# A change to a kernel

A Trainium2 kernel in raw Bass. Each change is traced through the code before it is run; then its result is given, and at the end why.

## The inputs

From the reference program:

~~~python
D_MODEL = 1024
BATCH = 1
SEQ = 1024
DEPTH = 1
N_META = 16
CHUNK = 128
HGRN_HEADS = 4
HGRN_HEAD_DIM = 128
HGRN_WIDTH = HGRN_HEADS * HGRN_HEAD_DIM
CONV_GROUPS = 4
CONV_WIDTH_CH = 512
CONV_K = 3
MIX_WIDTH = HGRN_WIDTH + CONV_WIDTH_CH
IN_PROJ_WIDTH = 4 * HGRN_WIDTH + 3 * CONV_WIDTH_CH
N_EXPERTS = 64
TOP_K = 8
EXPERT_FF = 256
SHARED_FF = 256
ROUTED_SCALE = 2.5
EXPERT_BLOCK = 128
EPS = 1e-6
kernel_name = 'hymba_hgrn2_shortconv_moe'
_drawn_inputs = setup_inputs
def setup_inputs(seed: int = 0) -> dict:
    key = jax.random.key(seed)
    ks = jax.random.split(key, 20)
    nrm = jax.random.normal
    return {
        'x': nrm(ks[0], (BATCH, SEQ, D_MODEL), jnp.float32),
        'meta_tokens': nrm(ks[1], (N_META, D_MODEL), jnp.float32),
        'norm_mix_g': 1.0 + 0.02 * nrm(ks[2], (DEPTH, D_MODEL), jnp.float32),
        'w_in': nrm(ks[3], (DEPTH, D_MODEL, IN_PROJ_WIDTH), jnp.float32) * D_MODEL ** -0.5,
        'lb_table': 0.5 * nrm(ks[4], (DEPTH + 1, HGRN_WIDTH), jnp.float32),
        'hgrn_norm_g': 1.0 + 0.02 * nrm(ks[5], (DEPTH, HGRN_WIDTH), jnp.float32),
        'conv_w': nrm(ks[6], (DEPTH, CONV_K, CONV_WIDTH_CH), jnp.float32) * CONV_K ** -0.5,
        'conv_norm_g': 1.0 + 0.02 * nrm(ks[7], (DEPTH, CONV_WIDTH_CH), jnp.float32),
        'w_out': nrm(ks[8], (DEPTH, MIX_WIDTH, D_MODEL), jnp.float32) * MIX_WIDTH ** -0.5,
        'norm_ffn_g': 1.0 + 0.02 * nrm(ks[9], (DEPTH, D_MODEL), jnp.float32),
        'w_router': nrm(ks[10], (DEPTH, D_MODEL, N_EXPERTS), jnp.float32) * D_MODEL ** -0.5,
        'router_bias': 0.01 * nrm(ks[11], (DEPTH, N_EXPERTS), jnp.float32),
        'w_gate_e': nrm(ks[12], (DEPTH, N_EXPERTS, D_MODEL, EXPERT_FF), jnp.float32) * D_MODEL ** -0.5,
        'w_up_e': nrm(ks[13], (DEPTH, N_EXPERTS, D_MODEL, EXPERT_FF), jnp.float32) * D_MODEL ** -0.5,
        'w_down_e': nrm(ks[14], (DEPTH, N_EXPERTS, EXPERT_FF, D_MODEL), jnp.float32) * EXPERT_FF ** -0.5,
        'w_gate_s': nrm(ks[15], (DEPTH, D_MODEL, SHARED_FF), jnp.float32) * D_MODEL ** -0.5,
        'w_up_s': nrm(ks[16], (DEPTH, D_MODEL, SHARED_FF), jnp.float32) * D_MODEL ** -0.5,
        'w_down_s': nrm(ks[17], (DEPTH, SHARED_FF, D_MODEL), jnp.float32) * SHARED_FF ** -0.5,
        'norm_final_g': 1.0 + 0.02 * nrm(ks[18], (D_MODEL,), jnp.float32),
    }
def setup_inputs(seed=0):
    import zlib
    import numpy as np
    out = dict(_drawn_inputs(seed))
    spreads = {}
    factors = {}
    for name, (base, spread) in spreads.items():
        noise = np.random.default_rng([zlib.crc32(name.encode()), seed]).standard_normal(out[name].shape)
        drawn = base * np.exp(spread * noise) if base else spread * noise
        out[name] = __import__('jax').numpy.asarray(drawn.astype(out[name].dtype))
    for name, factor in factors.items():
        out[name] = (out[name] * factor).astype(out[name].dtype)
    return out
~~~

## The kernel

This version passes the check below. Parts that the changes do not touch are left out, as marked.

~~~python
import itertools
import concourse.bass as bass
from concourse import mybir
from contextlib import ExitStack
F32 = mybir.dt.float32
F32R = mybir.dt.float32r
I32 = mybir.dt.int32
ALU = mybir.AluOpType
ACT = mybir.ActivationFunctionType
P = 128
D = 1024
KT = D // P
T = 1024
TT = T // P
META = 16
ALL = META + T
HEADS = 4
# ... lines 18 to 22 left out
LEVELS = [64, 32, 16, 8, 4, 2, 1]
CAP = 160
# ... lines 25 to 31 left out
TABLE_ROWS = E_N * CHUNKS + 1
ROUTED_SCALE = 2.5
KEPT = 5
COL_Q, COL_F, COL_I, COL_GB, COL_CV = 0, HW, 2 * HW, 3 * HW, 5 * HW
Z_LOW = -80.0
class Chain:
    def __init__(self, engine, sem):
        self.engine, self.sem, self.base, self.k = engine, sem, 0, 0
    def __call__(self, ins):
        ins.then_inc(self.sem, 1)
        self.k += 1
        self.engine.wait_ge(self.sem, self.base + self.k)
    def enter(self, i, steps):
        self.start = self.base + self.k
        self.steps, self.base, self.k = steps, i * steps + self.start, 0
    def leave(self, turns):
        assert self.k == self.steps, (self.k, self.steps)
        self.base, self.k = self.start + turns * self.steps, 0
def bcast(ap, n):
    return ap.rearrange("p (a o) -> p a o", o=1).to_broadcast([ap.shape[0], ap.shape[1], n])
def shared(nc, tensors):
    with ExitStack() as ctx:
        return [ctx.enter_context(nc.sbuf_tensor(name, shape, F32R)) for name, shape in tensors]
def setup(nc, ctx, ins, K):
    def sb(name, shape, dt=F32):
        return ctx.enter_context(nc.sbuf_tensor(name, shape, dt))
    K.ident = sb("ident", [P, P])
    K.ones = sb("ones", [P, P])
    K.tab = sb("tables", [P, max((3 + RUNS) * ITEMS, 2 * HW)])
    K.idx = K.tab[:, 0:ITEMS].bitcast(I32)
    K.gate = [K.tab[:, (1 + k) * ITEMS:(2 + k) * ITEMS] for k in range(2)]
    K.quart = K.tab[:, 3 * ITEMS:(3 + RUNS) * ITEMS].bitcast(I32)
    K.expert = sb("expert", [1, ITEMS], I32)
    K.pairs = sb("pairs", [1, 1], I32)
    K.eps = sb("eps", [P, 1])
    (K.WF,) = shared(nc, (("wf_parts", [P, 4, D]),))
    K.wi = sb("wi", [P, KT, HW])
    slots = K.wi[:, :, :].rearrange("p t n -> p (t n)")
    K.XQ = [slots[:, i * RUNS * DQ:(i + 1) * RUNS * DQ] for i in (0, 2)]
    K.XS0 = slots[:, RUNS * DQ:2 * RUNS * DQ].rearrange("p (t c) -> p t c", t=KT)
    K.slot = [slots[:, i * D:i * D + D] for i in range(4)]
    (K.WQ,) = shared(nc, (("wq_parts", [P, 12, D]),))
    K.place = sb("place", [P, 2 * 3 * KT * FF])
    K.s_g = [ctx.enter_context(nc.semaphore(f"gathered{i}")) for i in range(2)]
# ... lines 76 to 82 stand in the diff
    def keep(name, shape, dt=F32):
        return ctx_out.enter_context(nc.sbuf_tensor(name, shape, dt))
    (WI0,) = shared(nc, (("wi_high", [P, KT, HW]),))
    K.G = keep("G", [P, HEADS, T])
    (WI1,) = shared(nc, (("wi_low", [P, KT, HW]),))
    K.QO = keep("QO", [P, HEADS, T])
    K.GL, K.QH = (w[:, :, :].rearrange("p t n -> p (t n)").rearrange("p (h t) -> p h t", h=HEADS) for w in (WI0, WI1))
    at = 2 * HEADS * ALL + 2 * D
    K.LO3 = K.WQ[:, :, :].rearrange("p k n -> p (k n)")[:, at:at + D]
    K.V = K.place[:, 0:HEADS * ALL].rearrange("p (c t) -> p c t", t=ALL)
    K.ng = keep("ng", [P, 2, HEADS])
    with ExitStack() as ctx:
        def sb(name, shape, dt=F32):
            return ctx.enter_context(nc.sbuf_tensor(name, shape, dt))
        def ps(name, shape):
            return ctx.enter_context(nc.psum_tensor(name, shape, F32))
        sem = lambda n: ctx.enter_context(nc.semaphore(n))
        VT = sb("VT", [P, TT, HW])
        VM = K.tab[0:META, 0:HW]
        FP = K.G[:, :, :].rearrange("p h t -> p (h t)").rearrange("p (c h t) -> p c h t", c=TT, h=HEADS)
        FM = sb("FM", [P, HEADS, META])
        xt = K.place[:, 0:(TT + 1) * D].rearrange("p (j n) -> p j n", n=D)
        junk = K.place[:, (TT + 1) * D:(TT + 2) * D]
        xs = [K.place[:, (TT + 2 + i) * D:(TT + 3 + i) * D] for i in range(2)]
        (XP,) = shared(nc, (("xn_parts", [P, 2, D]),))
        XN = sb("xn", [P, 2, D])
        xn = [XN[:, i, :].rearrange("p (t n) -> p t n", t=KT) for i in range(2)]
        ss = sb("ss", [P, TT + 1])
        rstd = sb("rstd", [P, TT + 2])
        gmix = sb("gmix", [P, KT])
        wi = K.wi
        spare = wi[:, :, :].rearrange("p t n -> p (t n)")
        WI = (WI0, WI1)
        def chunk(a):
            return a.rearrange("p (t n) -> p t n", t=KT)
        (WLO,) = shared(nc, (("w_low", [P, 2, D]),))
        WB = sb("wbuf", [P, 2, D])
        wbuf = [chunk(WB[:, i, :]) for i in range(2)]
# ... lines 121 to 124 left out
        masks = sb("masks", [P, len(LEVELS), HEADS * 64], mybir.dt.int16)
# ... lines 126 to 140 left out
        lbt = rest[:, 288:288 + 2 * HEADS].rearrange("p (k h) -> p k h", h=HEADS)
        Z, EZ, SG, KK, BB, QS, QE, DK, KE, KTS, VC, ST, SCT = (tile(k, n) for k, n in enumerate(names))
        LF = Z
        DD, WW = ([spare[:, 2 * D + HW * (2 * k + i):2 * D + HW * (2 * k + i + 1)].rearrange("p (h t) -> p h t", h=HEADS)
                   for i in range(2)] for k in range(2))
        blast = sb("blast", [P, HEADS])
        oml, lb = lbw[:, 3, :], lbw[:, 2, :]
        bank = [ps(f"bank{i}", [P, 512]) for i in range(2)]
        bankm = ps("bankm", [P, 512])
        sc = [ps(f"sc{i}", [P, HEADS * P]) for i in range(2)]
        kt_ps, o_ps, st_ps = ps("kt_ps", [P, HEADS, P]), ps("o_ps", [P, HEADS, P]), ps("st_ps", [P, HEADS, P])
        pt = [s[:, :].rearrange("p (a n) -> p a n", a=4) for s in sc] + [kt_ps, o_ps]
        s_x = [sem(f"x_in{j}") for j in range(4)]
        s_m, s_wi = sem("meta_and_gmix_in"), [sem(f"wi_in{i}") for i in range(2)]
        s_c0, s_c = sem("consts_cleared"), sem("consts_set")
        s_ss, s_rt, s_rs = sem("squares_summed"), sem("root"), sem("rstd_ready")
        s_xs, s_tr = sem("x_scaled"), sem("x_transposed")
        s_ev, s_hi, s_lo = sem("xT_stored"), sem("xT_high"), sem("xT_low")
        s_w = [sem(f"w_in{i}") for i in range(4)]
        s_mm, s_out = sem("projected"), sem("projection_stored")
        s_cst0, s_cst = sem("masks_cleared"), sem("masks_set")
        s_d, s_t = sem("dve_steps"), sem("turns")
        s_vec, s_conv = sem("vectors_in"), sem("conv_steps")
        s_lbx, s_lbe = sem("lb_shifted"), sem("lb_exp")
        s_wsh, s_wsl = sem("w_high"), sem("w_low")
        s_pw, s_ph, s_pl = [sem(f"late_w_in{i}") for i in range(2)], sem("late_w_high"), sem("late_w_low")
        s_ps = [sem(f"late_w_stored{i}") for i in range(2)]
        s_ez, s_zz, s_fv, s_lf = sem("exp_z"), sem("z_held"), sem("f_ready"), sem("log_f")
        s_cp = sem("chunk_copied")
        s_blank, s_blanks = sem("blank_rows"), sem("blank_rows_written")
        blank, fill = xs[0], xs[1][:, 0:2 * CAP].rearrange("p (c w) -> p c w", w=2)
        tbl_rows = tbl_d.rearrange("(i c) w -> i (c w)", c=CAP)
        s_ow, s_oh = sem("wo_chunk_in"), sem("wo_chunk_scaled_high")
        s_ol, s_ost = sem("wo_chunk_low"), sem("wo_chunk_stored")
        wo_raw, wo_hi, wo_lo = XN[:, 0, :], XP[:, 1, 0:HW], XP[:, 1, HW:2 * HW]
        s_dd, s_ww0, s_ww, s_s, s_p = sem("decay_logs"), sem("decays"), sem("factors"), sem("scores"), sem("scores_kept")
        s_de, s_ee = sem("end_logs"), sem("end_decays")
# ... lines 178 to 184 stand in the diff
        NI = KT // 2
        FQ = V_GROUPS + 5 * L1
        LATE = 4 * HEADS
        CONV = 22
        CUTS = (0, META + 3 * P, META + 6 * P, ALL)
        BLOCKS = [slice(a, b) for a, b in zip(CUTS, CUTS[1:])]
        AHEAD = (2 * KT, 3 * KT // 2)
# ... lines 192 to 197 stand in the diff
            return META if order[c] == TT else P
        def tokens_of(c):
            return slice(0, META) if order[c] == TT else slice(META + order[c] * P, META + order[c] * P + P)
        @block.sync
        def _(sp):
            def load_x(j):
                if j >= 4:
                    sp.wait_ge(s_x[j - 4], 16)
                sp.dma_start(xt[:, j, :], x[:, j, :]).then_inc(s_x[j % 4], 16)
            load_x(0)
            sp.dma_start(gmix[:, :], ins["norm_mix_g"].rearrange("l (p t) -> p (l t)", t=KT)).then_inc(s_m, 16)
            sp.dma_start(xt[0:META, TT, :], ins["meta_tokens"]).then_inc(s_m, 16)
            for k in range(2):
                sp.dma_start(K.wi[:, 4 * k:4 * k + 4, :], w_in[:, 4 * k:4 * k + 4, COL_I:COL_I + HW]).then_inc(s_wi[k], 16)
            for j in range(1, TT):
                load_x(j)
            for s, col in ((0, COL_F), (1, COL_Q)):
                sp.dma_start(wbuf[s], w_in[:, :, col:col + P]).then_inc(s_w[s], 16)
            sp.dma_start(cw[:, :, :].rearrange("p k h -> p (k h)"), ins["conv_w"].rearrange("l k (h p) -> p (l k h)", p=P),
                         allow_slow_non_contiguous=True).then_inc(s_vec, 16)
            for k, name in enumerate(("hgrn_norm_g", "conv_norm_g")):
                sp.dma_start(K.ng[:, k, :], ins[name].rearrange("l (h p) -> p (l h)", p=P),
                             allow_slow_non_contiguous=True).then_inc(s_vec, 16)
            sp.wait_ge(s_tr, TT + 1)
            sp.dma_start(lbt[:, :, :], ins["lb_table"].rearrange("l (h p) -> p l h", p=P),
                         allow_slow_non_contiguous=True).then_inc(s_vec, 16)
            sp.wait_ge(s_blank, 3)
            for a in range(0, TABLE_ROWS, P):
                n = min(P, TABLE_ROWS - a)
                sp.dma_start(tbl_rows[a:a + n, :], fill[0:n, :, :].rearrange("i c w -> i (c w)")).then_inc(s_blanks, 16)
            for a in range(T, T + CAP, P):
                n = min(P, T + CAP - a)
                sp.dma_start(xn2_d[a:a + n, :], blank[0:n, :]).then_inc(s_blanks, 16)
                sp.dma_start(acc_d[a:a + n, :], blank[0:n, :]).then_inc(s_blanks, 16)
            with sp.Fori(1, L1) as i:
                for s, col in ((0, COL_F), (1, COL_Q)):
                    sp.wait_ge(s_wsl, i * 2 + (NI + s - 1))
# ... lines 235 to 238 left out
            for c in range(HEADS):
# ... lines 240 to 242 left out
                for half in range(2):
                    cols = slice(HW * half, HW * half + HW)
                    sp.wait_ge(s_ol, 2 * c + half + 1)
                    sp.dma_start(K.wo_high_d[:, c, cols], wo_hi.bitcast(F32)).then_inc(s_ost, 16)
                    sp.dma_start(K.wo_low_d[:, c, cols], wo_lo.bitcast(F32)).then_inc(s_ost, 16)
            sp.wait_ge(s_ost, 32 + 64 * HEADS)
        @block.gpsimd
        def _(pool):
# ... lines 251 to 262 left out
            def store_late(h, k):
                pool.wait_ge(s_pl, h * 4 + (k + 1))
                pool.sem_inc(s_t, 1)
                pool.dma_start(parts_d[:, bass.ds(h * 4 + k, 1), :, :], duo[k % 2].rearrange("p (o k) n -> p o k n", o=1)) \
# ... lines 267 to 275 left out
            for l, half in enumerate(LEVELS):
# ... lines 277 to 287 left out
            def load_parts(h, k):
                pool.wait_ge(s_ps[k % 2], 16 * (2 * h + k // 2 + 1))
                if h or k >= 2:
                    pool.wait_ge(s_mm, FQ + 10 * h + (-2, 0, 3, 6)[k])
                to = (K.WF[:, 0:2, :], WLO[:, :, :])[k % 2]
                pool.dma_start(to, parts_d[:, h * 4 + k, :, :]).then_inc(s_w[2 + k % 2], 16)
# ... lines 294 to 299 left out
            pool.sem_inc(s_conv, CONV)
# ... lines 301 to 304 left out
            step = Chain(pool, s_conv)
            step.base = CONV
            for h in range(HEADS):
                stored = FQ + 10 * h
# ... lines 309 to 334 left out
                assert step.k == CONV * (h + 1)
        @block.tensor
        def _(pe):
# ... lines 338 to 350 left out
            def values(j):
# ... lines 352 to 364 left out
                last.then_inc(s_mm, 1)
            def project(s, out, cols, base):
# ... lines 367 to 369 left out
                last.then_inc(s_mm, 1)
# ... lines 371 to 387 left out
            def pieces(hh, r, first, last):
                i = hh * 2 + r
                base = hh * 10 + (FQ + 6 * r)
# ... lines 391 to 393 left out
                for s in range(2):
                    for b, (out, cols) in enumerate(parts):
                        for t in range(KT):
                            if first <= k and (last is None or k < last):
# ... lines 398 to 403 left out
                                if t == KT - 1:
                                    done.then_inc(s_mm, 1)
                                yield max(cols.stop - cols.start, 2 * P)
                            k += 1
            def turn(hh, r, ahead):
                i = hh * 2 + r
                NS = len(LEVELS) + 1
                def level(l):
# ... lines 412 to 417 left out
                    else:
                        half = LEVELS[l - 1]
                        pe.wait_ge(s_ww, i * len(LEVELS) + l)
# ... lines 421 to 427 left out
                if ahead:
# ... lines 429 to 475 left out
        @block.scalar
        def _(act):
# ... lines 478 to 494 left out
            def keep_values(j):
                act.wait_ge(s_mm, j + 1)
# ... lines 497 to 550 left out
            def store(base, k, out, src):
                act.wait_ge(s_mm, base + k)
# ... lines 553 to 571 left out
            def store_f(i, base):
                act.wait_ge(s_mm, base + 1)
                act.sem_inc(s_t, 1)
                last = act.copy(FM[:, bass.ds(i, 1), :], bankm[:, 0:META])
                for b in range(3):
                    src = part_bank(b)[:, META if b == 0 else 0:]
                    first, n = max(CUTS[b] - META, 0) // P, src.shape[1] // P
                    if b:
                        act.wait_ge(s_mm, base + 1 + b)
# ... lines 581 to 600 left out
            base = FQ - 5
# ... lines 602 to 617 left out
            store(FQ, 1, *group(0, 0, 0))
            act.copy(QS[:, :, :], K.QO[:, :, 0:P]).then_inc(s_cp, 1)
            act.wait_ge(s_vec, 64)
            def turn(h, r, ahead):
                i = h * 2 + r
                base = h * 10 + (FQ + 6 * r)
# ... lines 624 to 633 left out
                def decays(l):
                    act.wait_ge(s_dd, i * len(LEVELS) + l + 1)
                    if l >= 2:
                        act.wait_ge(s_s, i * (len(LEVELS) + 1) + l)
                    act.activation(WW[(l + 1) % 2][:, :, :], DD[l % 2][:, :, :], ACT.Exp).then_inc(s_ww0, 1)
                act.wait_ge(s_oev, i + 1)
# ... lines 640 to 651 left out
                if ahead:
# ... lines 653 to 667 left out
                if ahead:
                    log_f(P, i + 3)
                    act.wait_ge(s_conv, h * CONV + (CONV if r == 0 else 2 * CONV - 2))
                    act.sem_inc(s_t, 1)
                    store(base, 7 if r == 0 else 5, *group(h + r, 1 - r, 0))
                if ahead:
                    act.wait_ge(s_ww, (i + 1) * len(LEVELS))
# ... lines 675 to 678 left out
                act.copy(K.QO[:, :, bass.ds(i * P, P)], o_ps[:, :, :]).then_inc(s_oev, 1)
# ... lines 680 to 684 left out
        @block.vector
        def _(dve):
# ... lines 687 to 776 left out
            dve.wait_ge(s_out, FQ - 2)
            dve.wait_ge(s_cst, 1 + len(LEVELS))
# ... lines 779 to 795 left out
            dve.sem_inc(s_oev, 1)
# ... lines 797 to 802 left out
            def turn(i, ahead):
                NL = len(LEVELS)
                def logs(l):
                    half = LEVELS[l]
# ... lines 807 to 811 left out
                def factors(l):
                    half = LEVELS[l]
                    w0, w1 = halves(WW[(l + 1) % 2], half)
                    dve.wait_ge(s_ww0, i * NL + l + 1)
                    tt(w0, w0, halves(KK[:, :, :], half)[0], ALU.mult)
                    tt(w1, w1, halves(QS[:, :, :], half)[1], ALU.mult).then_inc(s_ww, 1)
                def keep_scores(l):
                    half = LEVELS[l]
                    dve.wait_ge(s_s, i * (NL + 1) + l + 2)
                    dve.sem_inc(s_t, 1)
                    _, late = halves(SCT[:, :, :], half)
                    bank_v = sc[(l + 1) % 2][:, 0:HEADS * 64].rearrange("p (b r) -> p b r", r=half)
                    mask_v = masks[:, l, :].rearrange("p (b r) -> p b r", r=half)
                    step(nc.vector.copy_predicated(late, mask_v, bank_v))
                    dve.sem_inc(s_p, 1)
                logs(0)
                end_log(P)
                logs(1)
                dve.wait_ge(s_cp, i + 1)
                dve.sem_inc(s_t, 1)
                factors(0)
                logs(2)
                dve.wait_ge(s_s, i * (NL + 1) + 1)
                step(tt(SCT[:, :, :], sc[0][:, :].rearrange("p (h t) -> p h t", h=HEADS),
                        K.ident[:, :].rearrange("p (o t) -> p o t", o=1).to_broadcast([P, HEADS, P]), ALU.mult))
                dve.sem_inc(s_p, 1)
                for l in range(1, NL):
                    factors(l)
                    if l + 2 < NL:
                        logs(l + 2)
                    keep_scores(l - 1)
                    if l == 2:
                        dve.wait_ge(s_ee, i + 2)
                        step(tt(KE[:, :, :], KK[:, :, :], DK[:, :, :], ALU.mult))
                        dve.sem_inc(s_ke, 1)
                    if l == NL - 1:
                        step(nc.vector.tensor_copy(blast[:, :].rearrange("p (h o) -> p h o", o=1), QE[:, :, P - 1:P]))
                        tt(QE[:, :, :], QE[:, :, :], QS[:, :, :], ALU.mult)
                    if ahead and l == 1:
                        clamp(P, FP[:, bass.ds(i + 1, 1), :, :].rearrange("p o h t -> p (o h) t"))
                    if ahead and l >= 3:
                        sigmoid(slice(l - 3, l - 2), P, i + 3)
                    if ahead and l == NL - 1:
                        gate(P)
                keep_scores(NL - 1)
# ... lines 857 to 862 stand in the diff
                    last = stt(ST[:, h, :], ST[:, h, :], blast[:, h:h + 1], st_ps[:, h, :], ALU.mult, ALU.add)
                step(last)
                dve.sem_inc(s_stk, 1)
            with dve.Fori(0, HEADS - 1) as h:
                step.enter(h, 40)
                for r in range(2):
                    turn(h * 2 + r, True)
            step.leave(HEADS - 1)
            for r in range(2):
                turn(2 * HEADS - 2 + r, r == 0)
def turn_rows(nc, XS, XQ):
    return nc.vector.transpose(XS.rearrange("p t (s j) -> p s t j", s=RUNS),
                               XQ.rearrange("p (s i t) -> p s t i", s=RUNS, t=KT))
def phase_out_route(nc, ins, K, block, xn2_d, acc_d, tbl_d):
    w_out = ins["w_out"].rearrange("l (c p) n -> p (l c) n", p=P)
    x = ins["x"].rearrange("b (j p) n -> p (b j) n", p=P)
    G, YC = K.G, K.V[:, :, META:ALL]
    with ExitStack() as ctx:
        def sb(name, shape, dt=F32):
            return ctx.enter_context(nc.sbuf_tensor(name, shape, dt))
        def ps(name, shape):
            return ctx.enter_context(nc.psum_tensor(name, shape, F32))
        sem = lambda n: ctx.enter_context(nc.semaphore(n))
        wo = sb("wo", [P, HEADS, D])
        WO = ctx.enter_context(nc.sbuf_tensor("wo_high", [P, HEADS, D], F32R))
        wds = K.SW[:, 4 * D:6 * D].rearrange("p (f n) -> p f n", f=2)
        gffn = K.SW[:, 6 * D:7 * D]
        H = [K.SW[:, 7 * D:8 * D], sb("H1", [P, D])[:, :]] + K.slot
        NH = len(H)
        wgs, wus = (K.SW[:, 2 * k * D:2 * (k + 1) * D].rearrange("p (t f) -> p t f", t=KT) for k in range(2))
        work = K.place[:, HEADS * ALL:2 * HEADS * ALL]
        R = [work[:, i * D:i * D + D].rearrange("p (h t) -> p h t", h=2 * HEADS) for i in range(2)]
        X2 = [work[:, (2 + i) * D:(3 + i) * D] for i in range(2)]
        sg = [K.place[:, 2 * HEADS * ALL + i * HW:2 * HEADS * ALL + i * HW + HW].rearrange("p (h t) -> p h t", h=HEADS)
              for i in range(2)]
        last_hs = K.place[:, 2 * HEADS * ALL + 2 * D:2 * HEADS * ALL + 2 * D + 2 * P]
        tail = K.place[:, 2 * HEADS * ALL + 3 * D:]
# ... lines 900 to 909 left out
        before = K.place[:, 5 * KT * FF:5 * KT * FF + P]
# ... lines 911 to 923 left out
        td = [ps(f"td{i}", [P, 4, P]) for i in range(2)]
        gub = ps("gub", [P, 4, P])
        sm = ps("sm", [P, 4 * E_N])
        s_w, s_ws = sem("router_in"), sem("shared_in")
        s_wo, s_c = [sem(f"wo_in{i}") for i in range(2)], sem("gffn_in")
        s_h = [sem(f"h_in{i}") for i in range(NH)]
        s_k0, s_k = sem("patterns_cleared"), sem("patterns_set")
        s_sig, s_ag = sem("sigmoids"), sem("slots_written")
        s_sq, s_ms, s_rt = sem("squares"), sem("mean_squares"), sem("roots")
        s_y, s_op, s_h2 = sem("mixed"), sem("out_projected"), sem("residual_added")
        s_s2, s_r2, s_x2 = sem("squares_summed2"), sem("root2"), sem("xn2_ready")
        s_t2, s_e2 = sem("xn2_turned"), sem("xn2_kept")
        s_xw = [sem(f"xn2_written{i}") for i in range(2)]
        s_lg, s_sc, s_mk, s_ga, s_rk, s_sl = (sem(n) for n in ("logits", "scores_r", "chosen", "gates_r", "ranks", "ranks_read"))
        s_pay, s_sca, s_ti = sem("payload"), sem("table_scattered"), sem("table_in")
        s_gu, s_sg, s_hs, s_yd, s_a = (sem(n) for n in ("shared_gate_up", "sig_shared", "hidden_shared", "shared_out", "acc_tile"))
        s_ao = K.s_ao
        s_route, s_turns = sem("all_chosen_rows_indices"), sem("counted_experts_turned")
        s_tx, s_pre = sem("rest_repeated"), sem("first_weights_in")
        s_d = sem("dve_steps2")
        s_wg, s_mx, s_mh = sem("wo_parts_in"), sem("gated_mixed"), sem("gated_high")
        K.s_tile_done = s_a
        xn2v = xn2_d[0:T, :].rearrange("(j p) n -> p j n", p=P)
        accv = acc_d[0:T, :].rearrange("(j p) n -> p j n", p=P)
        tbl_rows = tbl_d.rearrange("(i c) w -> i (c w)", c=CAP)
        N_SET = 5
        LAG = 3
        SLOT_TILES = (2, 3, 4, 5)
        SOON = (2, 3)
        K.rows_kept = 16 * (TT - len(SLOT_TILES))
        def xT_of(j):
            return K.xT[:, :, j % KEPT * P:j % KEPT * P + P]
        def low_of(h):
            return K.LO[:, h, :] if h < HEADS - 1 else K.LO3
        def gu_of(j):
            return ms[0] if j == TT - 2 else gub
        def hs_of(j):
# ... lines 961 to 973 stand in the diff
                sp.dma_start(H[j], x[:, j, :]).then_inc(s_h[j], 16)
            sp.dma_start(wgs, ins["w_gate_s"].rearrange("l (p t) n -> p (l t) n", t=KT)).then_inc(s_ws, 16)
            sp.dma_start(wus, ins["w_up_s"].rearrange("l (p t) n -> p (l t) n", t=KT)).then_inc(s_ws, 16)
            sp.dma_start(wds[:, :, :], ins["w_down_s"].rearrange("l (f p) n -> p (l f) n", p=P)).then_inc(s_ws, 16)
            def write_acc(j):
                sp.wait_ge(s_a, j + 1)
                sp.dma_start(accv[:, j, :], H[j % NH]).then_inc(s_ag if j in SLOT_TILES else s_ao, 16)
            for j in range(TT):
                if j >= 5:
                    write_acc(j - 5)
                    if j - 5 + NH < TT:
                        sp.wait_ge(s_ao, 16 * (j - 4))
                        sp.dma_start(H[j - 5], x[:, j - 5 + NH, :]).then_inc(s_h[j - 5], 16)
                sp.wait_ge(s_x2, j + 1)
                sp.dma_start(xn2v[:, j, :], X2[j % 2]).then_inc(s_xw[j % 2], 16)
            for k in range(2):
                sp.wait_ge(s_xw[k], 16 * (TT // 2))
            sp.wait_ge(s_t2, TT)
            for e in range(2):
                for k, src in enumerate(expert_weights(ins)[:3 - e]):
                    sp.dma_start(K.WR[e][k][:, :].rearrange("p (o t f) -> p o t f", o=1, t=src.shape[2]), src[:, e:e + 1, :, :]) \
                        .then_inc(s_pre, 16)
            for j in range(TT - 5, TT):
                write_acc(j)
# ... lines 998 to 1003 stand in the diff
            pool.iota(e0[:, :], [[CHUNKS * CAP, E_N]], base=1, channel_multiplier=0, allow_small_or_imprecise_dtypes=True).then_inc(s_k, 1)
            pool.iota(pidx[:, :], [[0, 1]], base=-E_N, channel_multiplier=1, allow_small_or_imprecise_dtypes=True).then_inc(s_k, 1)
            pool.iota(twos, [[2, 32]], base=1, channel_multiplier=0, allow_small_or_imprecise_dtypes=True).then_inc(s_k, 1)
            pool.iota(pay[:, :, :, 0], [[P, TT], [0, TOPK]], base=0, channel_multiplier=1,
                      allow_small_or_imprecise_dtypes=True).then_inc(s_k, 1)
            pool.wait_ge(s_k0, 3)
            pool.affine_select(out=before[:, :], in_=before[:, :], compare_op=ALU.is_gt, fill=0.0,
                               base=0, pattern=[[1, P]], channel_multiplier=-1).then_inc(s_k, 1)
            for j in range(TT):
                for k in range(TOPK):
                    pool.wait_ge(s_pay, j * TOPK + k + 1)
                    pool.indirect_dma_start(tbl_d, bass.IndirectOffsetOnAxis(ap=si[:, j * TOPK + k:j * TOPK + k + 1], axis=0),
                                            pay[:, j, k, :], None).then_inc(s_sca, 16)
            pool.wait_ge(s_route, 2)
            pool.wait_ge(s_sca, 16 * TT * TOPK)
            pool.indirect_dma_start(tbl.rearrange("i c w -> i (c w)"), None, tbl_rows,
                                    bass.IndirectOffsetOnAxis(ap=rowi[:, :], axis=0)).then_inc(s_ti, 16)
            pool.wait_ge(s_ag, 16 * len(SLOT_TILES))
            pool.wait_ge(s_route, 3)
            quarters_d = xn2_d.rearrange("r (b n) -> (r b) n", b=QUARTERS)
            for n in range(2):
                for s in range(RUNS):
                    pool.indirect_dma_start(K.XQ[n][:, s * DQ:(s + 1) * DQ], None, quarters_d,
                                            bass.IndirectOffsetOnAxis(ap=K.quart[:, n * RUNS + s:n * RUNS + s + 1], axis=0)).then_inc(K.s_g[n], 16)
            pool.wait_ge(s_ti, 16)
        @block.tensor
        def _(pe):
            done = {"turn": 0, "down": 0}
            def means(j):
                pe.wait_ge(s_sq, j + 1)
                if j:
                    pe.wait_ge(s_rt, j)
                for k in range(2):
                    last = pe.matmul(ms[k][:, :, :].rearrange("p h t -> p (h t)"), K.ones[:, :],
                                     R[j % 2][:, HEADS * k:HEADS * k + HEADS, :].rearrange("p h t -> p (h t)"), start=True, stop=True)
                last.then_inc(s_ms, 1)
            def project(j, half, part):
                pe.wait_ge(s_y, 2 * j + part + 1)
                if part == 0:
                    if j:
                        pe.wait_ge(s_h2, 2 * (j - 1) + half + 1)
                    else:
# ... lines 1046 to 1052 stand in the diff
                        pe.matmul(op[half][:, :], high, WO[:, h, cols], start=False, stop=False)
                        pe.matmul(op[half][:, :], high, low_of(h)[:, cols], start=False, stop=False)
                        last = pe.matmul(op[half][:, :], low, WO[:, h, cols], start=False, stop=(h == HEADS - 1))
                    else:
                        pe.matmul(op[half][:, :], YC[:, h, rows], wo[:, h, cols], start=(h == 0), stop=False)
                if part:
                    last.then_inc(s_op, 1)
            def turn(j):
                pe.wait_ge(s_x2, j + 1)
                if j:
                    pe.wait_ge(s_e2, j)
                if done["down"]:
                    pe.wait_ge(s_a, done["down"])
                rows = X2[j % 2].rearrange("p (k t) -> p t k", t=KT)
                for t in range(KT):
                    last = pe.transpose(td[t // 4][:, t % 4, :], rows[:, t, :], K.ident[:, :])
                last.then_inc(s_t2, 1)
                done["turn"] += 1
            def logits(j):
                if j == 0:
                    pe.wait_ge(s_w, 32)
                pe.wait_ge(s_e2, j + 1)
                if j:
                    pe.wait_ge(s_sl, j)
                for t in range(KT):
                    last = pe.matmul(sm[:, 0:E_N], xT_of(j)[:, t, :], wr[:, t, :], start=(t == 0), stop=(t == KT - 1))
                last.then_inc(s_lg, 1)
            def ranks(j):
                if j == 0:
                    pe.wait_ge(s_k, N_SET)
                pe.wait_ge(s_mk, j + 1)
                last = pe.matmul(sm[:, E_N:2 * E_N], before[:, :], MK[:, :], start=True, stop=(j == 0))
                if j:
                    last = pe.matmul(sm[:, E_N:2 * E_N], K.ones[:, :], MS[:, :], start=False, stop=True)
                last.then_inc(s_rk, 1)
            def hidden_free(j):
                if j == 0:
                    pe.wait_ge(s_ws, 48)
# ... lines 1091 to 1171 left out
        @block.scalar
        def _(act):
# ... lines 1174 to 1178 left out
            def roots(j):
                act.wait_ge(s_ms, j + 1)
                for k in range(2):
                    last = act.activation(R[j % 2][:, HEADS * k:HEADS * k + HEADS, :], ms[k][:, :, :], ACT.Sqrt,
                                          bias=K.eps[:, 0:1], scale=1.0 / P)
                last.then_inc(s_rt, 1)
            def keep(j):
                act.wait_ge(s_t2, j + 1)
                if j >= KEPT:
                    act.wait_ge(s_gu, j - KEPT + 1)
                for k in range(2):
                    last = act.copy(xT_of(j)[:, 4 * k:4 * k + 4, :], td[k][:, :, :])
                last.then_inc(s_e2, 1)
            def row_squares(j):
                if j:
                    act.wait_ge(s_s2, j)
                act.wait_ge(s_h2, 2 * j + 2)
                if j >= 2:
                    act.wait_ge(s_t2, j - 1)
                    act.wait_ge(s_xw[j % 2], 16 * (j // 2))
                act.activation(X2[j % 2], H[j % NH], ACT.Square, accum_out=sh[:, j:j + 1]).then_inc(s_s2, 1)
                act.wait_ge(s_s2, j + 1)
                act.activation(sh[:, TT + j:TT + j + 1], sh[:, j:j + 1], ACT.Sqrt, bias=K.eps[:, 0:1], scale=1.0 / D).then_inc(s_r2, 1)
            def score(j):
                act.wait_ge(s_lg, j + 1)
                if j:
                    act.wait_ge(s_ga, j)
                act.activation(SC[:, :], sm[:, 0:E_N], ACT.Sigmoid).then_inc(s_sc, 1)
            def shared_sigmoid(j):
                act.wait_ge(s_gu, j + 1)
                if j:
                    act.wait_ge(s_hs, j)
                act.activation(sgs[:, :, :], gu_of(j)[:, 0:2, :], ACT.Sigmoid).then_inc(s_sg, 1)
            def gate_sigmoid(j):
                if j >= 2:
                    act.wait_ge(s_y, 2 * j - 2)
                act.activation(sg[j % 2], G[:, :, j * P:j * P + P], ACT.Sigmoid).then_inc(s_sig, 1)
# ... lines 1216 to 1221 stand in the diff
            gate_sigmoid(1)
            squares(1)
            gated_high(0)
            roots(1)
            for j in range(TT):
                if j + 2 < TT:
                    squares(j + 2)
                    roots(j + 2)
                if j >= 1:
                    keep(j - 1)
                if j + 1 < TT:
                    gated_high(j + 1)
                row_squares(j)
                if j >= 1:
                    score(j - 1)
                if j >= LAG:
                    shared_sigmoid(j - LAG)
                if j + 2 < TT:
                    gate_sigmoid(j + 2)
            keep(TT - 1)
            score(TT - 1)
            for j in range(TT - LAG, TT):
                shared_sigmoid(j)
        @block.vector
        def _(dve):
            step = Chain(dve, s_d)
            tt, ts, stt = nc.vector.tensor_tensor, nc.vector.tensor_scalar, nc.vector.scalar_tensor_tensor
            def mix(j):
                dve.wait_ge(s_rt, j + 1)
                r, cols = R[j % 2], slice(j * P, j * P + P)
                conv, gated = r[:, HEADS:2 * HEADS, :], r[:, 0:HEADS, :]
                step(nc.vector.reciprocal(conv, conv))
                for h in range(HEADS):
                    last = stt(YC[:, h, cols], YC[:, h, cols], K.ng[:, 1, h:h + 1], conv[:, h, :], ALU.mult, ALU.mult)
                last.then_inc(s_y, 1)
                if j:
                    residual(j - 1, 0)
# ... lines 1259 to 1329 left out
            mix(0)
# ... lines 1331 to 1333 left out
            for j in range(TT):
                if j + 1 < TT:
                    mix(j + 1)
# ... lines 1337 to 1397 left out
def expert_weights(ins):
    return (ins["w_gate_e"].rearrange("l e (p t) f -> p (l e) t f", t=KT),
            ins["w_up_e"].rearrange("l e (p t) f -> p (l e) t f", t=KT),
            ins["w_down_e"].rearrange("l e (f p) n -> p (l e) f n", p=P))
def phase_experts(nc, ins, K, block, xn2_d, acc_d, out):
    weights = expert_weights(ins)
    WR = K.WR
    with ExitStack() as ctx:
        def sb(name, shape, dt=F32):
            return ctx.enter_context(nc.sbuf_tensor(name, shape, dt))
        def ps(name, shape):
            return ctx.enter_context(nc.psum_tensor(name, shape, F32))
        sem = lambda n: ctx.enter_context(nc.semaphore(n))
# ... lines 1411 to 1423 left out
        quarters_d = xn2_d.rearrange("r (b n) -> (r b) n", b=QUARTERS)
        acc_q = acc_d.rearrange("r (j n) -> (r j) n", j=QUARTERS)
# ... lines 1426 to 1443 left out
        accv = acc_d[0:T, :].rearrange("(j p) n -> p j n", p=P)
# ... lines 1445 to 1450 left out
        @block.sync
        def _(sp):
# ... lines 1453 to 1472 left out
            sp.dma_start(gf[:, :], ins["norm_final_g"].rearrange("(o n) -> o n", o=1).to_broadcast([P, D])).then_inc(s_gf, 16)
# ... lines 1474 to 1489 left out
        @block.gpsimd
        def _(pool):
# ... lines 1492 to 1508 left out
            def add_rows(n, q, ending):
# ... lines 1510 to 1518 left out
                pool.indirect_dma_start(acc_d, bass.IndirectOffsetOnAxis(ap=si[q][0][:, :], axis=0), YE[q][:, :], None,
# ... lines 1520 to 1523 left out
            def turn_(i, q, ahead):
                n = i * 2 + q
                if ahead >= 2:
                    gather(q, n + 4)
                add_rows(n, q, ahead < 2)
# ... lines 1529 to 1546 left out
        @block.tensor
        def _(pe):
# ... lines 1549 to 1579 left out
            def turn_(i, q, ahead):
                n = i * 2 + q
                if ahead >= 1:
# ... lines 1583 to 1598 left out
        @block.scalar
        def _(act):
# ... lines 1601 to 1626 left out
            def turn_(i, q, ahead):
                n = i * 2 + q
                if ahead >= 1:
                    high_down(q, n, i + 1)
                if ahead >= 1:
                    sigmoid(0, n + 1)
                if ahead >= 3:
                    gather_rows(q, n + 4, i * LANDED + 2 * LANDED)
                if ahead == 1:
                    high_down(1 - q, n + 1, i + (q + 1))
                if ahead >= 1:
# ... lines 1638 to 1666 left out
        @block.vector
        def _(dve):
# ... lines 1669 to 1688 left out
            def turn_(i, q, ahead):
                n, o = i * 2 + q, 1 - q
                low_down(q, n)
                if ahead >= 2:
                    turned(q, n + 2, i * LANDED + 2 * LANDED)
                if ahead >= 1:
                    hidden(0, o, n + 1)
                    hidden(1, o, n + 1)
            turned(1, None, LANDED)
            hidden(0, 0, 0)
            hidden(1, 0, 0)
            last = pairs(dve)
            with dve.Fori(0, last) as i:
                step.enter(i, 12)
                for q in two:
                    turn_(i, q, 2)
            step.leave(last)
            turn_(last, 0, 2)
            turn_(last, 1, 1)
            turn_(last + 1, 0, 0)
            dve.wait_ge(s_gf, 16)
            for j in range(TT):
                dve.wait_ge(s_r, j + 2)
                nc.vector.reciprocal(rt[:, j:j + 1], rt[:, j:j + 1]).then_inc(s_o, 1)
                dve.wait_ge(s_o, 2 * j + 1)
                nc.vector.scalar_tensor_tensor(A[j][:, :], A[j][:, :], rt[:, j:j + 1], gf[:, :], ALU.mult, ALU.mult).then_inc(s_o, 1)
def build(nc, ins, out):
    xn2_d = nc.dram_tensor("xn2_rows", (T + CAP, D), F32, kind="Internal").ap()
    acc_d = nc.dram_tensor("acc_rows", (T + CAP, D), F32, kind="Internal").ap()
    tbl_d = nc.dram_tensor("slot_table", (TABLE_ROWS * CAP, 2), F32, kind="Internal").ap()
    wo_parts_d = [nc.dram_tensor(f"wo_{part}_rows", (P, HEADS, D), F32, kind="Internal").ap() for part in ("high", "low")]
    parts_d = nc.dram_tensor("late_parts", (P, 4 * HEADS, 2, D), F32R, kind="Internal").ap()
    class Kept:
        pass
    K = Kept()
    K.wo_high_d, K.wo_low_d = wo_parts_d
    with ExitStack() as ctx, ExitStack() as both:
        setup(nc, ctx, ins, K)
        with ExitStack() as wide:
            (K.XH,) = shared(nc, (("xT_high", [P, KT, ALL]),))
            K.xT = wide.enter_context(nc.sbuf_tensor("xT", [P, KT, KEPT * P], F32))
            K.LO = wide.enter_context(nc.sbuf_tensor("wo_low", [P, HEADS - 1, D], F32R))
            wide.enter_context(nc.sbuf_tensor("to_xT_high", [P, KT * (ALL - KEPT * P) - (HEADS - 1) * D], F32))
# ... lines 1732 to 1739 stand in the diff
        "w_router", "router_bias", "w_gate_e", "w_up_e", "w_down_e", "w_gate_s", "w_up_s", "w_down_s", "norm_final_g"]
def kernel(**inputs):
    import numpy as np
    import concourse.bacc as bacc
    from concourse.bass_utils import run_bass_kernel_spmd
    nc = bacc.Bacc("TRN2", target_bir_lowering=False, num_devices=1)
    arrays, ins = {}, {}
    for name in _INS:
        a = np.ascontiguousarray(inputs[name])
        arrays[f"in_{name}"] = a
        ins[name] = nc.dram_tensor(f"in_{name}", a.shape, mybir.dt.from_np(a.dtype), kind="ExternalInput").ap()
    out = nc.dram_tensor("out_0", (1, T, D), F32, kind="ExternalOutput").ap()
    build(nc, ins, out)
    r = run_bass_kernel_spmd(nc, [arrays], core_ids=[0])
    return r.results[0]["out_0"]
~~~

## The check

Each version is built for the chip and then run in the instruction-level simulator with its race detector on. The run must end, and the outputs must be finite and agree with the reference within bounds. A version can fail by a data race, a semaphore race, a deadlock, NaN or inf, wrong values, a read of memory that it has not written, or a refusal by the build. The simulator fills memory that was never written with NaN and refuses most reads of bytes that still belong to an earlier tile.

## Change 1, to the kernel above

~~~diff
--- before.py
+++ after.py
@@ -76,7 +76,7 @@
     K.s_ao = ctx.enter_context(nc.semaphore("acc_written"))
     K.s_xk = ctx.enter_context(nc.semaphore("x_turned"))
     K.WR = [[K.place[:, (3 * i + k) * KT * FF:(3 * i + k + 1) * KT * FF] for k in range(3)] for i in range(2)]
-def phase_front(nc, ctx_out, ins, K, parts_d, xn2_d, acc_d, tbl_d):
+def phase_front(nc, ctx_out, ins, K, block, parts_d, xn2_d, acc_d, tbl_d):
     w_out = ins["w_out"].rearrange("l (c p) n -> p (l c) n", p=P)
     w_in = ins["w_in"].rearrange("l (p t) n -> p (l t) n", t=KT)
     x = ins["x"].rearrange("b (j p) n -> p (b j) n", p=P)
@@ -178,7 +178,6 @@
         s_ke, s_kt, s_kts = sem("k_end"), sem("k_end_turned"), sem("k_end_stored")
         s_kq = sem("kq_ready")
         s_o, s_oev, s_st, s_stk = sem("o_ready"), sem("o_stored"), sem("state_term"), sem("state_kept")
-        block = ctx.enter_context(nc.Block())
         order = list(range(TT + 1))
         L1, L2 = HEADS, TT
         V_GROUPS = TT + 1
@@ -192,6 +191,10 @@
         BETWEEN = [HW * n for n in (3, 8, 11, 14, 17, 20, 23)]
         BEFORE_TURN = HW * 25
         HALVES = [slice(META, META + 4 * P), slice(META + 4 * P, ALL)]
+        K.s_last_rows, K.rows_done = s_oev, 2 * HEADS + 1
+        K.s_pool_steps, K.pool_done = s_conv, CONV * (HEADS + 1)
+        K.s_projected, K.all_projected = s_mm, FQ + 10 * HEADS
+        K.s_decays, K.values_copied = s_ww0, len(LEVELS) * (2 * HEADS - 1) + 1
         def part_bank(b):
             return (bankm, bank[0], bank[1])[b][:, 0:CUTS[b + 1] - CUTS[b]]
         def rows_of(c):
@@ -857,6 +860,8 @@
                 if ahead:
                     sums(P, i + 3)
                     dve.sem_inc(s_kq, 1)
+                if not ahead:
+                    return
                 dve.wait_ge(s_st, i + 2)
                 dve.wait_ge(s_o, i + 1)
                 for h in range(HEADS):
@@ -961,13 +966,17 @@
             return last_hs.rearrange("p (f t) -> p f t", f=2) if j == TT - 1 else hs
         @block.sync
         def _(sp):
+            sp.dma_start(WO[:, 0:2, :].bitcast(F32), K.wo_high_d[:, 0:2, :]).then_inc(s_wg, 16)
+            sp.wait_ge(K.s_decays, K.values_copied)
             for k in range(2):
                 sp.dma_start(wo[:, :, 512 * k:512 * k + 512], w_out[:, HEADS:KT, 512 * k:512 * k + 512]).then_inc(s_wo[k], 16)
-            sp.dma_start(WO[:, :, :].bitcast(F32), K.wo_high_d).then_inc(s_wg, 16)
+            sp.wait_ge(K.s_projected, K.all_projected)
+            sp.dma_start(WO[:, 2:HEADS, :].bitcast(F32), K.wo_high_d[:, 2:HEADS, :]).then_inc(s_wg, 16)
             sp.dma_start(K.LO[:, :, :].bitcast(F32), K.wo_low_d[:, 0:HEADS - 1, :]).then_inc(s_wg, 16)
-            sp.dma_start(K.LO3.bitcast(F32), K.wo_low_d[:, HEADS - 1, :]).then_inc(s_wg, 16)
             sp.dma_start(H[0], x[:, 0, :]).then_inc(s_h[0], 16)
             sp.dma_start(gffn[:, :], ins["norm_ffn_g"].to_broadcast([P, D])).then_inc(s_c, 16)
+            sp.wait_ge(K.s_last_rows, K.rows_done)
+            sp.dma_start(K.LO3.bitcast(F32), K.wo_low_d[:, HEADS - 1, :]).then_inc(s_wg, 16)
             sp.dma_start(wr, ins["w_router"].rearrange("l (p t) n -> p (l t) n", t=KT)).then_inc(s_w, 16)
             sp.dma_start(bias, ins["router_bias"].to_broadcast([P, E_N])).then_inc(s_w, 16)
             for j in range(1, NH):
@@ -998,6 +1007,7 @@
             sp.wait_ge(s_pre, 16 * 5)
         @block.gpsimd
         def _(pool):
+            pool.wait_ge(K.s_last_rows, K.rows_done)
             pool.memset(before[:, :], 1.0).then_inc(s_k0, 1)
             pool.iota(lowi[:, :], [[0, 1]], base=0, channel_multiplier=1, allow_small_or_imprecise_dtypes=True).then_inc(s_k0, 1)
             pool.iota(rowc[:, :], [[0, 1]], base=0, channel_multiplier=CHUNKS, allow_small_or_imprecise_dtypes=True).then_inc(s_k0, 1)
@@ -1046,7 +1056,7 @@
                         pe.wait_ge(s_wo[half], 16)
                 rows, cols = slice(j * P, j * P + P), slice(512 * half, 512 * half + 512)
                 if part and j == 0 and half == 0:
-                    pe.wait_ge(s_wg, 48)
+                    pe.wait_ge(s_wg, 64)
                 for h in range(HEADS):
                     if part:
                         high, low = K.QH[:, h, rows], K.GL[:, h, rows]
@@ -1216,6 +1226,7 @@
             def gated_high(j):
                 act.wait_ge(s_mx, j + 1)
                 act.activation(K.QH[:, :, j * P:j * P + P], R[j % 2][:, 0:HEADS, :], ACT.Copy).then_inc(s_mh, 1)
+            act.wait_ge(K.s_pool_steps, K.pool_done)
             squares(0)
             roots(0)
             gate_sigmoid(0)
@@ -1732,8 +1743,8 @@
             with ExitStack() as mix:
                 (K.XL,) = shared(nc, (("xT_low", [P, KT, ALL]),))
                 K.SW = mix.enter_context(nc.sbuf_tensor("SW", [P, KT * ALL], F32))
-                phase_front(nc, mix, ins, K, parts_d, xn2_d, acc_d, tbl_d)
                 block = both.enter_context(nc.Block())
+                phase_front(nc, mix, ins, K, block, parts_d, xn2_d, acc_d, tbl_d)
                 phase_out_route(nc, ins, K, block, xn2_d, acc_d, tbl_d)
         phase_experts(nc, ins, K, block, xn2_d, acc_d, out)
 _INS = ["x", "meta_tokens", "norm_mix_g", "w_in", "lb_table", "hgrn_norm_g", "conv_w", "conv_norm_g", "w_out", "norm_ffn_g",
~~~

### Trace

1. Hunks, in order.
 - `phase_front` takes `block`; its own `nc.Block()` goes, and with it the all-engine join at its end.
 - `K` gains four pairs: `s_oev`/9, `s_conv`/110, `s_mm`/69, `s_ww0`/50.
 - DVE front `turn`: returns before the state update when `not ahead`.
 - Sync of `phase_out_route`: `WO` load split in two, waits on `s_ww0`, `s_mm`, `s_oev`; `LO3` load moved later.
 - Pool: wait `s_oev` before the memset of `before`.
 - PE: `s_wg` 48 becomes 64.
 - ACT: wait `s_conv` before `squares(0)`.
 - `build`: the block opens before `phase_front`.

2. Are the four counts reachable and exact? `FQ = V_GROUPS + 5 * L1` = 9 + 20 = 29, and 29 + 40 = 69. The base of `pieces` is `hh * 10 + (FQ + 6 * r)`: six groups for r=0 and four for r=1. At hh=3, r=1 the base is 65 and the last count is 69.
 `s_oev` has one `dve.sem_inc` and one increment per turn on `act.copy(K.QO...)`, eight turns, so 9 only after the last copy.
 `s_conv` starts with `pool.sem_inc(s_conv, CONV)` and the assertion `step.k == CONV * (h + 1)` ends at 88 steps, so 110.
 `s_ww0` rises seven times per turn; 50 is `decays(0)` of turn 7. The counts agree with their sources, and each is monotone with no clear printed.

3. Could the waits form a cycle? Front sync ends at `s_ost` 288 and has no later front duty. Pool reaches its `s_oev` wait after its own 88 steps, with `s_conv` at 110; ACT reaches its `s_conv` wait after its eighth and last `s_oev` increment. The last ACT copy depends on PE and DVE front work, and no printed front wait names a semaphore of the second phase. No cycle.

4. The early return. In turn 7 the skipped lines wait `s_st` 9 and `s_o` 8, update `ST`, and raise `s_stk`. Does anything still need that `s_stk`? The state kept by turn 6 feeds turn 7; there is no turn 8. `step.enter(h, 40)` counts only loop turns, where `turn(..., True)` never returns early, so the 40 in `leave` holds. Turn 6 is called with `r == 0`, True, so it also updates. With the return, DVE no longer reads `st_ps` after the last `s_o`.

5. `wo` against the front's `VT`. `VT` is [P, 8, 512], 16384 bytes per partition, the first tensor of the front stack; `wo` is [P, 4, 1024], also 16384 bytes and first of the next stack. The DMA therefore overwrites `VT`. The wait is 50, the first decay of turn 7. `VC` is named as the chunk copy of the values; its copy lies in omitted ACT lines. ACT is strict FIFO by the Trainium skill's TensorE page, so a copy issued before that decay is covered. The printed lines do not show its position; the name `values_copied` is the only hint, which is not proof.

6. `WO`. It starts where `FM` did: 64 floats of `FM`, then `XN`/`XP` of 2048. `WO[:, 0:2, :]` is 2048 floats: `FM` and the first 1984 of `XN`. This load has no new wait. Is `XP` still read? `wo_raw`, `wo_hi`, `wo_lo` live there, and sync has waited `s_ost` for 288, so both stores of all eight halves have landed; the same wait orders the DRAM read of `wo_high_d`. The last read of `FM` is in omitted lines; it is the meta chunk's, done before the turns.
 `WO[:, 2:HEADS, :]` covers the last `XN` floats, `ss`, `rstd`, `gmix` and most of `WLO`. `WLO` is a PE operand of the late projections; `s_mm` 69 closes it.

7. `K.LO` sits after `K.xT` inside the old `XH` (5120 to 8192 of 8320 floats); `H[0]` and `gffn` are `SW` floats 6144 to 8192 over `XL`. Both are projection operands, and the 69 wait precedes all three DMAs. `LO3` is floats 10368 to 11392 of `WQ`/`place`, loaded after `s_oev` 9. `s_wg` then counts 16 × 4 = 64, and PE waits the full 64: no partial-count hazard.

8. PSUM. Front uses eight tensors of one bank: `bank` two, `bankm`, `sc` two, `kt_ps`, `o_ps`, `st_ps`. The second phase's first PE write is `means(0)` after `s_sq`, raised by ACT after its last `o_ps` copy. DVE's last bank read, `keep_scores(6)`, ends with `s_p`; whether turn 7's `o_ps` matmuls wait for it is in omitted PE lines, though they are the consumers of `SCT`. GpSimd cannot read PSUM. So no printed reader is left when `means(0)` starts.

9. ACT. `squares(0)` writes `R[0]`, `place` floats from 4160. Pool's convolution may still be using `place`, since in turn 7 ACT skips `act.wait_ge(s_conv, ...)` (the turn is not ahead; turn 6 reached only 88). The added wait for 110 closes that, and it also orders `YC` before `mix`, which waits `s_rt`.
 `squares(7)` reads the QO block whose copy raised `s_oev` to 9. Does ACT learn of it? Sync waits 9, then `LO3` raises `s_wg`, PE waits 64, then `s_op` and `s_h2`, and ACT's `row_squares(0)` waits `s_h2` 2. `squares(7)` comes at j=5, later. Closed.

10. Sync after `s_oev` 9 does not wait `s_conv`. Could pool's head-3 steps (88 to 110) still read something that sync then fills? Sync writes `LO3`, `wr`, `bias`, `H1`, four slots of `wi` and `SW`. `wi` and `SW` hold no visible pool data. `H1` begins after `WO`, over the tail of `WLO`, all of `masks` and the start of what omitted lines 126 to 140 allocate. If `cw`, the convolution weights, is among them, H[1] could race with pool's reads. The place of `cw` and of pool's scratch is not printed. This remains open as a possibility, not a finding.

11. Pool. `before` (floats 10240 to 10368) and the iotas overlay front data; pool's own convolution precedes them on its queue and `Chain` waits for each of its steps, and 9 on `s_oev` puts DVE's masks and PE's `o` work behind. `before` overlays `blank`, whose DMA reads were in early front work; the wait on `s_blanks` is not printed. The table scatter waits `s_pay`, far later, behind sync's `s_wg` chain.

12. Semaphores of `phase_front` are named after their context closes. No printed line clears or reissues them; `K.s_tile_done = s_a` is handed over in the same way across an open block. The Trainium skill gives 256 semaphores per NeuronCore, of which some are reserved; the front takes about 65 and the second phase about 50, which leaves room even without reuse.

13. Weighing. Every region visibly reused has a wait matched to its last visible user, and the counts are exact. The riskiest new access is the `H1`/`LO3` filling by sync with pool possibly still in head 3, then the unguarded `WO[:, 0:2, :]`, closed by `s_ost` 288. A race, if any, would come from the omitted placements. The forecast is a pass, with a data race as the alternative.

Verdict before the run: it passes the check (chance of passing: 64 in 100).

### Result

The version failed with a data race.

~~~text
RaceCondition: Single-core race (core 0)
WRITE(place) without proper synchronization with prior op READ(place) which is Pool instruction #171, but this WRITE is only synchronized with Pool instructions through #161. The current op is SDMA packets on HWDGE queue of SP (qSPDynamicHW) engines 0,1,2,3,4,5,6,7,8,9,10,11,12,13,14,15 (#60 on engine 0).
Prior Instruction I-519 :  PL TensorTensor wait:S[conv_steps]>=107 out=[dt.float32@place_set+3904:[[12288, 128], [1, 256]]] in=[dt.float32@place_set+3904:[[12288, 128], [1, 256]], dt.float32@place_set+11856:[[12288, 128], [1, 256]]] op=AluOpType.add  update:S[conv_steps]++1
Current Instruction I-3558 :  SP DMACopy out=[dt.float32@place_set+11392:[[12288, 128], [1, 512]]] in=[dt.float32@in_w_router_set:[[512, 128], [1, 512]]] queue=qSPDynamicHW mode=Copy oob_is_err=True cce_op=AluOpType.bypass single_packet=False ant_dge_precooked=True  update:S[router_in]+=16
~~~

## Trying a fix

Step 10 left this open: the write is the `wr` load (`router_in`, floats 11392 to 11904); the read is pool's add at 11856, waiting for `conv_steps` 107. Sync must wait for 110, before `LO3`, so every later load into pool's likely scratch is covered.

~~~diff
--- before.py
+++ after.py
@@ -977,4 +977,5 @@
             sp.dma_start(gffn[:, :], ins["norm_ffn_g"].to_broadcast([P, D])).then_inc(s_c, 16)
             sp.wait_ge(K.s_last_rows, K.rows_done)
+            sp.wait_ge(K.s_pool_steps, K.pool_done)
             sp.dma_start(K.LO3.bitcast(F32), K.wo_low_d[:, HEADS - 1, :]).then_inc(s_wg, 16)
             sp.dma_start(wr, ins["w_router"].rearrange("l (p t) n -> p (l t) n", t=KT)).then_inc(s_w, 16)
~~~

The count 110 is pool's last convolution step, so `LO3`, `wr`, `bias` and the `H` loads follow every pool read and write of the front. Pool needs nothing from sync's later queue, and ACT already waits for the same count, so no deadlock is expected. The remaining risk is a second race in left-out front lines, such as PE's last state product, or an unguarded first write of the second phase on DVE. Chance of passing: 70 in 100.

The patched version passed the check.

The run confirms that sync's wait for 110 clears the reported race; the patched version was not run on a chip. The patch cures the fault and gives up only some overlap: `LO3` and all that sync issues after it now wait for the convolution. "the `H` loads follow" is false for `H[0]`, which is issued before the new wait. That pool's scratch also lies under `LO3` is a guess at left-out lines; the reported race by itself needs the wait only before the `wr` load. "Pool needs nothing from sync's later queue" is true only of pool's work up to count 110: afterwards pool waits for `s_ag`, which sync's `write_acc` raises. That is no cycle, because sync's new wait is met by then.

## Why change 1 failed

By the Trainium skill's overview, engines run in parallel and synchronize only through semaphores, so a chip too could let router weights land on scratch that pool is still adding. Before the change, the join at the end of the front's own block stood between the two. `s_oev` at 9 counts ACT's copies and one DVE increment, and says nothing of pool's last steps.

The trace in hindsight. Step 10 asked the right question but tested it against `H1` and left it "a possibility, not a finding". Its list named `wr`, yet no step located `wr`. Step 9 had already said that the convolution "may still be using `place`" and that the added ACT wait closes it; that wait orders ACT, not sync's DMAs.

The printed clue was the diff itself: ACT received a wait for `s_conv` 110 and sync did not, though `LO3` ends at float 11392 of `place`, just where the printed view `tail` begins. The exact columns of `wr` and of the scratch come from the message.

Step 13's "Every region visibly reused has a wait matched to its last visible user" was therefore unsupported for sync. Step 2's count of 110 for `s_conv` holds, and it is the count that the patch makes sync wait for.

To carry over. When a block boundary between two phases is removed, check for each engine or queue that reads or writes reused memory that its access is ordered after every earlier access by another engine or queue that conflicts with it, by its own wait or through a chain of semaphores. A wait placed on ACT orders a DMA issued by sync only if sync in turn waits for something that follows ACT's wait.
